# Three mixed sequence blocks: gated recurrence, rotary attention, LRU with dilated attention

A Trainium2 kernel in raw Bass, and a series of changes to it. Each change is traced through the code, then its result is given.

Each stage streams weight chunks by DMA into `raw`; ScalarE casts them, and the tensor engine multiplies them with the moving operand into the eight banks of `acc`, four banks per task. VectorE reads each task out with `read_out`, which adds the two halves of a bank, and then stores, adds a residual, convolves or gates. Between these products run the recurrence, attention, LRU and dilated-attention stages, which reuse the same banks and overlay their scratch tiles on shared SBUF. GpSimd builds most of the partial sums for the norms, and a matmul with `ones` totals them over partitions. Every order between engines is an explicit semaphore count such as `acc_free`, `z_ready` or `moving_ready`, and `drain` separates dependent instructions of one engine.

## The inputs

The reference program's inputs, by name, type and shape:

~~~text
x: float32 [1, 256, 2048]
w_in_ab: float32 [1, 2048, 7168]
hgrn_lb_table: float32 [3, 1024]
hgrn_norm_g: float32 [1, 1024]
gmlp_ln_g: float32 [1, 1024]
gmlp_ln_b: float32 [1, 1024]
gmlp_ws: float32 [1, 8, 128, 128]
gmlp_bias: float32 [1, 8, 128]
w_out_ab: float32 [1, 2048, 2048]
w_in_attn: float32 [1, 2048, 3072]
q_norm_g: float32 [1, 128]
k_norm_g: float32 [1, 128]
w_out_attn: float32 [1, 2048, 2048]
ffn_up: float32 [2, 2048, 11264]
ffn_conv_w: float32 [2, 3, 11264]
ffn_conv_b: float32 [2, 11264]
ffn_down: float32 [2, 5632, 2048]
ln1_g: float32 [2, 2048]
ln1_b: float32 [2, 2048]
ln2_g: float32 [2, 2048]
ln2_b: float32 [2, 2048]
ln_pre_g_2: float32 [1, 2048]
w_in_2: float32 [1, 2048, 18432]
conv_w_2: float32 [1, 4, 2048]
conv_b_2: float32 [1, 2048]
w_rg_2: float32 [1, 16, 128, 128]
b_rg_2: float32 [1, 2048]
w_ig_2: float32 [1, 16, 128, 128]
b_ig_2: float32 [1, 2048]
lru_lambda_2: float32 [1, 2048]
w_rnn_out_2: float32 [1, 2048, 2048]
w_attn_out_2: float32 [1, 1024, 2048]
w_o_2: float32 [1, 2048, 2048]
ln_post_g_2: float32 [1, 2048]
~~~

## The kernel

This version passes the check below. Parts that the changes do not touch are left out, as marked.

~~~python
import math
from contextlib import ExitStack
import numpy as np
import concourse.bass as bass
from concourse import mybir
from concourse.alu_op_type import AluOpType as ALU
F32 = mybir.dt.float32
F32R = mybir.dt.float32r
I32 = mybir.dt.int32
ACT = mybir.ActivationFunctionType
AX = mybir.AxisListType.X
P = 128
T = 256
DM = 2048
MT = DM // P
FF = 5632
FT = FF // P
FG = FT // 4
HT = 1024 // P
CK, CF = 4, 4
CHUNK = CK * CF * P
ALPHA = (2.0 * 2) ** 0.25
LN_EPS, RMS_EPS = 1e-5, 1e-6
SEG = 64
NSEG = T // SEG
LRU_C = 8.0
WINDOWS = ((128, 1), (512, 4), (2048, 16))
STAGES = [("mix0_in", 14, 4), ("mix0_out", 4, 4),
# ... lines 29 to 39 left out
NCHUNKS = _c
_READY = ["mix0_in", "mix0_out", "up0", "attn_in", "attn_out", "up1", "rnn_in", "rnn_out"]
# ... lines 42 to 44 left out
PARS = [("hgrn_lb_table", 3 * HT), ("hgrn_norm_g", HT), ("gmlp_ln_g", HT), ("gmlp_ln_b", HT),
# ... lines 46 to 54 left out
NPAR = _c
CONS = [("ident", P), ("seg_start", T), ("fw_mask", 4 * P), ("bw_mask", 4 * P),
# ... lines 57 to 63 left out
NCON = _c
def program(nc, d, stop=None):
    ctx = ExitStack()
    with ctx:
# ... lines 68 to 85 left out
        WSIZE = 4 * 4 * (T + 2) * 2 + 2 * 4 * 4 * T
# ... lines 87 to 95 left out
        fence = ctx.enter_context(nc.sbuf_tensor("fence", [P, (sbuf_end - nc.sbuf_base + 3) // 4], F32))
        names = [0]
        def over(start, pieces):
            out, o = [], start
            for shape in pieces:
                names[0] += 1
                out.append(place(f"over{names[0]}", shape, F32, o))
                o += (4 * int(np.prod(shape[1:])) + 31) // 32 * 32
            return out, o
        acc = ctx.enter_context(nc.psum_tensor("acc", [P, 8, 2 * T], F32))
# ... lines 106 to 110 left out
        def sem(name):
            return ctx.enter_context(nc.semaphore(name))
# ... lines 113 to 142 left out
        def col(name, i=0, n=1):
            return par[:, bass.ds(PAR0[name] + i, n)]
        def loop(eng, trips, unroll=False):
            if trips == 1 or unroll:
                yield from range(trips)
            else:
                with eng.Fori(0, trips) as i:
                    yield i
        def cast_chunk(act, n, slot):
            act.wait_ge(raw_landed[slot], 16 * (n // 2 + 1) if isinstance(n, int) else n * 8 + (16 - 8 * slot))
            if not isinstance(n, int) or n >= 2:
                act.wait_ge(chunk_used, n - 1)
            nc.scalar.activation(whi[:, slot, :], raw[:, slot, :], ACT.Copy).then_inc(weights_hi, 1)
# ... lines 156 to 159 left out
        def drive(eng, name, piece, after_task, unroll=False, mid_task=None):
            per, nch = 2, NCHUNK_OF[name]
            for i in loop(eng, NTASK[name] // per, unroll):
                for t in range(per):
                    for c in range(1, nch):
                        at_c = t * nch + c
                        n = CHUNK0[name] + i * (per * nch) + at_c
                        if not isinstance(n, int) or n + 1 < nchunks:
                            piece(eng, n + 1, (at_c + 1) % 2)
                        if c == nch - 1:
                            if not isinstance(n, int) or n + 2 < nchunks:
                                piece(eng, n + 2, at_c % 2)
                            if after_task:
                                after_task(i, t, TASK0[name] + i * per + t, n)
                        elif mid_task:
                            mid_task(i, t, c)
# ... lines 176 to 201 left out
        def x_moving(k, a, b):
            return xhl[:, k, a:b]
        def hid_moving(k, a, b):
            return hid[:, k, a:b]
        def ready_from(name):
            def ready(pe, c):
                pe.wait_ge(moving_ready, READY0[name] + c + 1)
            return ready
        def halves(bank):
            return acc[:, bank, :].rearrange("p (h n) -> p n h", h=2)
        def read_out(dst, bank):
            return nc.vector.tensor_reduce(dst, halves(bank), AX, ALU.add)
        def dve_store(first_tile):
            def after(i, t, task, n):
                nc.vector.wait_ge(chunk_used, n + 1)
                for f in range(CF):
                    o = read_out(u[:, bass.ds(first_tile + i * 8 + t * 4 + f, 1), :].squeeze(1), 4 * t + f)
                o.then_inc(acc_free, 1)
            return after
        def dve_residual(occ):
            def after(i, t, task, n):
                nc.vector.wait_ge(chunk_used, n + 1)
                for f in range(CF):
                    o = read_out(etmp[:, f, :], 4 * t + f)
                o.then_inc(acc_free, 1)
                nc.vector.drain()
                for f in range(CF):
                    zt = z[:, bass.ds(i * 8 + t * 4 + f, 1), :].squeeze(1)
                    o = nc.vector.scalar_tensor_tensor(zt, zt, ALPHA, etmp[:, f, :], ALU.mult, ALU.add)
                o.then_inc(z_ready, 1)
            return after
        def act_squares(occ, src):
            def after(i, t, task, n):
                m = 4 * occ + i * 2 + t
                if occ < 4:
                    nc.scalar.wait_ge(z_ready, m + 1)
                else:
                    nc.scalar.wait_ge(acc_free, task + 3)
                nc.scalar.wait_ge(sq_used, m)
                nc.scalar.activation(esq[:], src[:, bass.ds(i * 8 + t * 4, 4), :], ACT.Square)\
                    .then_inc(sq_ready, 1)
            return after
        def pool_sums(occ, src):
            pool = nc.gpsimd
            if occ == 4:
                pool.wait_ge(sums_ready, 5)
            elif occ == 5:
                pool.wait_ge(acc_free, TASK0["last_out"] + 3)
            else:
                pool.wait_ge(z_ready, 4 * occ + 1)
            pool.memset(zsum[:], 0.0)
            pool.drain()
            for i in loop(pool, 2):
                for t in range(2):
                    pool.wait_ge(sq_ready, 4 * occ + i * 2 + t + 1)
                    for f in range(4):
                        if src is not None:
                            pool.tensor_tensor(zsum[:, 0:T], zsum[:, 0:T],
                                               src[:, bass.ds(i * 8 + t * 4 + f, 1), :].squeeze(1), ALU.add)
                        pool.tensor_tensor(zsum[:, T:2 * T], zsum[:, T:2 * T], esq[:, f, :], ALU.add)
                        pool.drain()
                    pool.engine_nop().then_inc(sq_used, 1)
            pool.engine_nop().then_inc(partials, 1)
        def pe_sums(pe, s):
            pe.wait_ge(partials, s + 1)
            nc.tensor.matmul(acc[:, 0, :], ones[:], zsum[:], start=True, stop=True).then_inc(sums_ready, 1)
        def dve_mean_var(s, width):
            dve = nc.vector
            dve.wait_ge(sums_ready, s + 1)
            dve.tensor_scalar(mu[:], acc[:, 0, 0:T], 1.0 / width, None, ALU.mult)
            dve.drain()
# ... lines 273 to 277 left out
        def act_rstd(v, e, src=None, scale=1.0):
            act = nc.scalar
            if src is None:
                act.wait_ge(var_ready, v + 1)
                src = var[:]
            act.activation(var[:], src, ACT.Ln, bias=eps[:, e:e + 1], scale=scale)
            act.drain()
            act.activation(rstd[:], var[:], ACT.Exp, scale=-0.5).then_inc(rstd_ready, 1)
        def wide(t2, n):
            return t2.unsqueeze(1).to_broadcast([P, n, T])
# ... lines 288 to 292 left out
        def hi_part(act, q, src, dst=None):
            dst = xhl[:, 4 * q:4 * q + 4, :] if dst is None else dst
            nc.scalar.activation(dst[:, :, 0:T], src, ACT.Copy).then_inc(x_hi, 1)
# ... lines 296 to 331 left out
                def c(first, f):
                    return par[:, bass.ds(first + i * 4 + f, 1)]
# ... lines 334 to 344 left out
            def after(i, t, task, n):
                dve.wait_ge(chunk_used, n + 1)
                pad = vpad if t else gpad
                for f in range(CF):
                    o = read_out(pad[:, f, 1:T + 1], 4 * t + f)
                o.then_inc(acc_free, 1)
                dve.drain()
                done = layer * FG + i
                if t == 0:
                    dve.wait_ge(hid_ready, done)
                    conv(gpad, gconv, i, 0).then_inc(gate_conv, 1)
                else:
                    conv(vpad, vconv, i, 1).then_inc(val_conv, 1)
            return after
        def act_silu(layer):
            def after(i, t, task, n):
                if t == 0:
                    nc.scalar.wait_ge(gate_conv, layer * FG + i + 1)
                    nc.scalar.activation(gconv[:], gconv[:], ACT.Silu).then_inc(gate_silu, 1)
            return after
# ... lines 365 to 376 left out
        def hid_from(layer):
            def ready(pe, c):
                pe.wait_ge(hid_ready, layer * FG + c + 1)
            return ready
# ... lines 381 to 395 left out
        MIX_BIAS_ONES = ones[0:1, :]
        def utile(first, n, i):
            return u[:, bass.ds(i * n + first, n), :]
        def pcol(name, off=0):
            return par[:, PAR0[name] + off:PAR0[name] + off + 1]
        def segs(t3):
            return t3.rearrange("p a (s c) -> p (a s) c", c=SEG)
        kv_order = [[(a, sg) for a in range(4) for sg in ((0, 1, 2) if a < 2 else (3, 2, 1)) if sg % 2 == odd]
                    for odd in range(2)]
        def kv_place(a, sg):
            i = kv_order[sg % 2].index((a, sg))
            return acc[:, 3 + 2 * (sg % 2) + i // 4, (i % 4) * P:(i % 4 + 1) * P]
# ... lines 408 to 455 left out
        def hgrn_dve(dve):
            dve.memset(prob[:], 0.0)
            for g in loop(dve, 4):
# ... lines 459 to 490 left out
                o.then_inc(hg["cum"], 1)
                dve.wait_ge(hg["factors"], g + 1)
                dve.tensor_tensor(klast[:], klast[:], key[:], ALU.mult).then_inc(hg["klast"], 1)
                dve.tensor_tensor(kmid[:], kmid[:], key[:], ALU.mult).then_inc(hg["kmid"], 1)
                dve.wait_ge(hg["kv_ps"], g + 1)
                for j in range(3):
                    if j == 2:
                        dve.wait_ge(hg["score_ps"], g + 1)
                    for a in range(4):
                        sg = j if a < 2 else NSEG - 1 - j
                        kv = kv_place(a, sg)
                        if j == 0:
                            o = dve.tensor_copy(state[:, a, j, :], kv)
                        else:
                            o = dve.scalar_tensor_tensor(state[:, a, j, :], state[:, a, j - 1, :],
                                                         decay[:, a, sg:sg + 1], kv, ALU.mult, ALU.add)
                    if j < 2:
                        dve.drain()
                o.then_inc(hg["state"], 1)
                for dr, mask in enumerate((fwm, bwm)):
                    o = dve.copy_predicated(prob[:, 4 * dr:4 * dr + 4, :], mask[:].bitcast(I32),
                                            acc[:, 1 + dr, :].rearrange("p (a n) -> p a n", a=4))
                o.then_inc(hg["prob"], 1)
                dve.wait_ge(hg["rn"], g + 1)
                for hh in range(2):
                    dve.scalar_tensor_tensor(osq[:, hh, :], acc[:, 7, hh * T:hh * T + T],
# ... lines 517 to 519 left out
            dve.tensor_reduce(zsum[:, 0:T], u[:, V0:V0 + HT, :].rearrange("p m n -> p n m"), AX, ALU.add)
            dve.wait_ge(gm["sq"], 1)
            dve.tensor_reduce(zsum[:, T:2 * T], gm_sq[:].rearrange("p m n -> p n m"), AX, ALU.add)\
               .then_inc(partials, 1)
# ... lines 524 to 541 left out
                    a = slice(2 * dr, 2 * dr + 2)
                    pool.tensor_tensor(qmid[:, a, :], qmid[:, a, :], utile(Q0, 2, g), ALU.mult)
                    pool.tensor_tensor(qcum[:, a, :], qcum[:, a, :], utile(Q0, 2, g), ALU.mult)
                pool.drain()
                pool.engine_nop().then_inc(hg["qs"], 1)
        def hgrn_pe(pe):
            for g in loop(pe, 4):
                pe.wait_ge(hg["vin"], g + 1)
                for b in range(2):
                    for hh in range(2):
                        o = nc.tensor.transpose(acc[:, 0, (2 * b + hh) * P:(2 * b + hh + 1) * P],
                                                vin[:, hh, b * P:(b + 1) * P], ident[:])
                o.then_inc(hg["vtok_ps"], 1)
# ... lines 555 to 560 left out
                o.then_inc(hg["ktok_ps"], 1)
                pe.wait_ge(hg["ktok"], g + 1)
                pe.wait_ge(hg["vtok"], g + 1)
                for a in range(4):
                    for j in range(3):
                        sg = j if a < 2 else NSEG - 1 - j
                        rows = slice(SEG * (sg % 2), SEG * (sg % 2) + SEG)
                        o = nc.tensor.matmul(kv_place(a, sg), ktok[rows, 2 * a + sg // 2, :],
                                             vtok[rows, sg // 2, a % 2, :], start=True, stop=True)
                o.then_inc(hg["kv_ps"], 1)
                pe.wait_ge(hg["kmid"], g + 1)
                pe.wait_ge(hg["qs"], g + 1)
                for a in range(4):
                    for b in range(2):
                        i = 2 * a + b
                        o = nc.tensor.matmul(acc[:, 1 + i // 4, (i % 4) * P:(i % 4 + 1) * P],
                                             kmid[:, a, b * P:(b + 1) * P], qmid[:, a, b * P:(b + 1) * P],
                                             start=True, stop=True)
                o.then_inc(hg["score_ps"], 1)
                pe.wait_ge(hg["prob"], g + 1)
                pe.wait_ge(hg["state"], g + 1)
# ... lines 582 to 592 left out
                o.then_inc(hg["out_ps"], 1)
                pe.wait_ge(hg["sq"], g + 1)
                nc.tensor.matmul(acc[:, 0, :], ones[:], osq[:].rearrange("p a n -> p (a n)"),
                                 start=True, stop=True).then_inc(hg["ms_ps"], 1)
# ... lines 597 to 619 left out
        SCALE = float(P) ** -0.5
        NPAIR = 10
        def flat(x):
            return x.rearrange("p a n -> p (a n)")
        def attn_act(act):
            act.wait_ge(acc_free, TASK0["attn_out"] + 2)
            for i in loop(act, NPAIR // 2):
                for b in range(2):
# ... lines 628 to 632 left out
                    act.drain()
                    act.activation(r_rn[:, b], r_rn[:, b], ACT.Exp, scale=-0.5).then_inc(at_["rn"], 1)
            act.wait_ge(at_["turned"], NPAIR)
            for g in loop(act, 4):
                act.wait_ge(moving_ready, g + READY0["attn_out"])
                act.activation(q_st[:], utile(0, 4, g), ACT.Copy)
                act.activation(v_in[:], utile(20, 1, g).squeeze(1), ACT.Copy).then_inc(at_["copied"], 1)
                act.wait_ge(at_["max"], g + 1)
                for h in range(4):
                    for b in range(2):
                        i = 2 * h + b
                        o = act.activation(p_row[:, i, :], acc[:, h, b * T:(b + 1) * T], ACT.Exp,
                                           bias=mx[:, i:i + 1], scale=SCALE, accum_out=rs[:, i:i + 1])
                o.then_inc(at_["exp"], 1)
                act.wait_ge(at_["ptok_ps"], g + 1)
                for h in range(4):
# ... lines 649 to 653 left out
        def attn_dve(dve):
            dve.wait_ge(at_["con"], 48)
            for i in loop(dve, NPAIR // 2):
                for b in range(2):
                    m = i * 2 + b
                    pair = utile(2 * b, 4, i)[:, 0:2, :]
                    dve.wait_ge(at_["sq"], m + 1)
                    dve.tensor_scalar(r_g[:, b], pair, col("qk_norm_g", m), None, ALU.mult).then_inc(at_["g"], 1)
                    dve.wait_ge(at_["rot_ps"], m + 1)
                    dve.tensor_tensor(pair, acc[:, 2 + b, :].rearrange("p (a n) -> p a n", a=2),
                                      wide(sin1[:], 2), ALU.mult)
                    dve.drain()
                    dve.wait_ge(at_["cos"], m + 1)
                    dve.tensor_tensor(pair, pair, r_cos[:, b], ALU.add)
                    dve.drain()
                    dve.wait_ge(at_["rn"], m + 1)
                    dve.tensor_tensor(pair, pair, r_rn[:, b], ALU.mult).then_inc(at_["turned"], 1)
            for g in loop(dve, 4):
                dve.wait_ge(at_["vtok_ps"], g + 1)
                dve.tensor_copy(flat(v_tok[:]), acc[:, 4, 0:T]).then_inc(at_["vtok"], 1)
                dve.wait_ge(at_["score_ps"], g + 1)
                dve.tensor_reduce(mx[:], acc[:, 0:4, :].rearrange("p h (b n) -> p (h b) n", b=2), AX, ALU.max)
                dve.drain()
                dve.tensor_scalar(mx[:], mx[:], -SCALE, None, ALU.mult).then_inc(at_["max"], 1)
                dve.wait_ge(at_["exp"], g + 1)
                dve.reciprocal(rs[:], rs[:])
                dve.drain()
                dve.tensor_tensor(p_row[:], p_row[:], rs[:].unsqueeze(2).to_broadcast([P, 8, T]), ALU.mult)\
                   .then_inc(at_["prob"], 1)
                dve.wait_ge(x_hi, g + READY0["attn_out"] + 1)
                dst = xhl[:, bass.ds(g * 4, 4), :]
                dve.tensor_tensor(dst[:, :, T:2 * T], acc[:, 0:2, :].rearrange("p b (h n) -> p (b h) n", h=2),
                                  dst[:, :, 0:T].bitcast(F32), ALU.subtract).then_inc(moving_ready, 1)
        def attn_pool(pool):
            pool.wait_ge(at_["con"], 48)
            for i in loop(pool, NPAIR // 2):
                for b in range(2):
                    m = i * 2 + b
                    pool.wait_ge(at_["g"], m + 1)
                    pool.tensor_tensor(r_cos[:, b], r_g[:, b], wide(cos1[:], 2), ALU.mult).then_inc(at_["cos"], 1)
        def attn_pe(pe):
            pe.wait_ge(at_["con"], 48)
            for i in loop(pe, NPAIR // 2):
                for b in range(2):
                    m = i * 2 + b
                    pe.wait_ge(at_["sq"], m + 1)
                    nc.tensor.matmul(acc[:, b, :], ones[:], flat(r_sq[:, b]), start=True, stop=True)\
                        .then_inc(at_["ms_ps"], 1)
# ... lines 702 to 704 left out
            for g in loop(pe, 4):
# ... lines 706 to 709 left out
                for h in range(4):
                    for b in range(2):
                        o = nc.tensor.matmul(acc[:, h, b * T:(b + 1) * T], q_st[:, h, b * P:(b + 1) * P],
                                             utile(16, 1, g).squeeze(1), start=True, stop=True)
                o.then_inc(at_["score_ps"], 1)
                pe.wait_ge(at_["prob"], g + 1)
                pe.wait_ge(at_["vtok"], g + 1)
# ... lines 717 to 722 left out
                pe.wait_ge(at_["ptok"], g + 1)
                for h in range(4):
                    for sb in range(2):
                        o = nc.tensor.matmul(acc[:, h // 2, (h % 2) * T:(h % 2 + 1) * T], v_tok[:, sb, :],
                                             p_tok[:, h, sb * T:(sb + 1) * T], start=(sb == 0), stop=(sb == 1))
                o.then_inc(at_["out_ps"], 1)
            pe.wait_ge(moving_ready, READY0["attn_out"] + 4)
        XC0, R0, IG0 = MT, 2 * MT, 3 * MT
        UX0, UG0, XC0, R0, IG0 = 0, MT, 2 * MT, 3 * MT, 4 * MT
        (w_gates,), end = over(W0, [[P, 2, MT, P]])
        assert end <= W0 + WSIZE
        ru = {n: sem("ru_" + n) for n in ("con", "abs", "e", "cols", "conv", "ps", "exp", "log", "tanh", "bsq",
                                          "sqrt", "silu", "done")}
        NBR, NBI, NSP, TMP = 0, MT, 2 * MT, 3 * MT
        def rnn_act(act):
            act.wait_ge(ru["abs"], 1)
            act.activation(nrg[:, TMP:TMP + MT], nrg[:, TMP:TMP + MT], ACT.Exp, scale=-1.0).then_inc(ru["e"], 1)
            act.wait_ge(ru["cols"], 1)
            for i in loop(act, 2):
                for b in range(8):
                    m = i * 8 + b
                    act.wait_ge(ru["ps"], m + 1)
                    act.activation(u[:, bass.ds(m + R0, 1), :].squeeze(1), acc[:, b, 0:T], ACT.Exp,
                                   bias=nrg[:, bass.ds(m + NBR, 1)], scale=-1.0)
                    act.activation(u[:, bass.ds(m + IG0, 1), :].squeeze(1), acc[:, b, T:2 * T], ACT.Exp,
                                   bias=nrg[:, bass.ds(m + NBI, 1)], scale=-1.0).then_inc(ru["exp"], 1)
            for q in loop(act, 4):
                act.wait_ge(ru["log"], q + 1)
                act.activation(utile(UX0, 4, q), utile(R0, 4, q), ACT.Exp)
                act.activation(utile(R0, 4, q), utile(R0, 4, q), ACT.Tanh).then_inc(ru["tanh"], 1)
            for q in loop(act, 4):
                act.wait_ge(ru["bsq"], q + 1)
                act.activation(utile(XC0, 4, q), utile(XC0, 4, q), ACT.Sqrt, scale=-1.0).then_inc(ru["sqrt"], 1)
            for q in loop(act, 4):
                act.activation(utile(UG0, 4, q), utile(UG0, 4, q), ACT.Silu).then_inc(ru["silu"], 1)
        def rnn_dve(dve):
            lam = par[:, PAR0["lru_lambda_2"]:PAR0["lru_lambda_2"] + MT]
            c = lambda at0: nrg[:, at0:at0 + MT]
            dve.wait_ge(par_landed, 16)
            dve.scalar_tensor_tensor(c(TMP), lam, -1.0, lam, ALU.mult, ALU.max).then_inc(ru["abs"], 1)
            b = PAR0["b_rg_2"]
            dve.tensor_scalar(nrg[:, NBR:NBR + 2 * MT], par[:, b:b + 2 * MT], -1.0, None, ALU.mult)
            dve.wait_ge(ru["e"], 1)
            dve.tensor_scalar(c(NSP), c(TMP), 2.0, None, ALU.add)
            dve.drain()
            dve.reciprocal(c(NSP), c(NSP))
            dve.drain()
            dve.tensor_tensor(c(TMP), c(TMP), c(NSP), ALU.mult)
            dve.drain()
            sq, ser = u[:, 5 * MT, 0:MT], u[:, 5 * MT, MT:2 * MT]
            dve.tensor_tensor(sq, c(TMP), c(TMP), ALU.mult)
            dve.memset(ser, 1.0 / 19)
            dve.drain()
            for k in range(8, -1, -1):
                dve.tensor_tensor(ser, ser, sq, ALU.mult)
                dve.drain()
# ... lines 779 to 784 left out
            dve.drain()
            dve.tensor_scalar(c(NSP), c(TMP), -LRU_C, None, ALU.mult).then_inc(ru["cols"], 1)
            cw = PAR0["conv_w_2"]
            for i in loop(dve, MT // 4):
# ... lines 789 to 794 left out
                for s in (1, 2, 3):
# ... lines 796 to 800 left out
                    if s < 3:
                        dve.drain()
                o.then_inc(ru["conv"], 1)
            for q in loop(dve, 4):
                dve.wait_ge(ru["exp"], q * 4 + 4)
# ... lines 806 to 812 left out
                for f in range(4):
                    x = u[:, bass.ds(q * 4 + f + R0, 1), :].squeeze(1)
                    o = dve.tensor_scalar(x, x, nrg[:, bass.ds(q * 4 + f + NSP, 1)], None, ALU.mult)
                o.then_inc(ru["log"], 1)
                dve.tensor_tensor(g, g, utile(XC0, 4, q), ALU.mult)
            for q in loop(dve, 4):
                dve.wait_ge(ru["tanh"], q + 1)
                a, xq = utile(UX0, 4, q), utile(XC0, 4, q)
                dve.tensor_tensor(xq, a, a, ALU.mult)
                dve.drain()
                dve.scalar_tensor_tensor(xq, xq, 1.0, utile(R0, 4, q), ALU.add, ALU.mult).then_inc(ru["bsq"], 1)
            for q in loop(dve, 4):
                dve.wait_ge(ru["sqrt"], q + 1)
                g = utile(IG0, 4, q)
                dve.tensor_tensor(g, g, utile(XC0, 4, q), ALU.mult)
# ... lines 828 to 831 left out
                dve.drain()
                dve.wait_ge(ru["silu"], q + 1)
                dve.tensor_tensor(utile(UX0, 4, q), utile(R0, 4, q), utile(UG0, 4, q), ALU.mult)\
                   .then_inc(ru["done"], 1)
        def rnn_pe(pe):
            pe.wait_ge(ru["con"], 16)
            for m in range(MT):
                pe.wait_ge(ru["conv"], m // 4 + 1)
                if m >= 8:
                    pe.wait_ge(ru["exp"], m - 7)
                for j in range(2):
                    o = nc.tensor.matmul(acc[:, m % 8, j * T:(j + 1) * T], w_gates[:, j, m, :], u[:, XC0 + m, :],
                                         start=True, stop=True)
                o.then_inc(ru["ps"], 1)
            pe.wait_ge(ru["exp"], MT)
        QD, KD, VD, AG = 2 * MT, 2 * MT + 12, 2 * MT + 24, 2 * MT + 36
        OD = MT
        (perm2, cos2, sin2, mask0, mask1, t_cos, t_rot), end = over(
            W0, [[P, P], [P, T], [P, T], [P, 3 * P], [P, 3 * T], [P, 2, 2 * T], [P, 2, 2 * T]])
        assert end <= W0 + WSIZE
        (dq, dv), end = over(U0 + 4 * 24 * T, [[P, 3, T], [P, 3, T]])
        assert end <= U0 + 4 * 32 * T
        (dvt, dp0, dp1, dt0, dt1, dmx, drs), end = over(
            U0 + 4 * 72 * T, [[P, 6, P], [P, 3 * P], [P, 3 * T], [P, 3, P], [P, 6, P], [P, 2], [P, 2]])
        assert end <= W0
        dl = {n: sem("dl_" + n) for n in ("con", "rot_ps", "cos", "turned", "copied", "vtok_ps", "vtok", "score_ps",
                                          "max", "exp", "prob", "ptok_ps", "ptok", "out_ps", "out", "silu", "gated",
                                          "o_done")}
        def dil_act(hf):
            def run(act):
                act.wait_ge(dl["turned"], 12 * hf + 12)
                for h in loop(act, 4):
                    n = h + 4 * hf
# ... lines 865 to 874 left out
                    act.activation(dp1[:], dp1[:], ACT.Exp, bias=dmx[:, 1:2], accum_out=drs[:, 1:2])\
                       .then_inc(dl["exp"], 1)
                    act.wait_ge(dl["ptok_ps"], n + 1)
                    act.activation(flat(dt0[:]), acc[:, 5, 0:3 * P], ACT.Copy)
# ... lines 879 to 882 left out
        def dil_dve(hf):
            def run(dve):
                dve.wait_ge(dl["con"], 80)
                for i in loop(dve, 6):
                    for b in range(2):
                        m = i * 2 + b + 12 * hf
                        pair = utile(QD + 2 * b, 4, i)[:, 0:2, :]
                        dve.wait_ge(dl["rot_ps"], m + 1)
                        dve.tensor_tensor(t_rot[:, b, :].rearrange("p (a n) -> p a n", a=2),
                                          acc[:, b, :].rearrange("p (a n) -> p a n", a=2), wide(sin2[:], 2), ALU.mult)
                        dve.drain()
                        dve.wait_ge(dl["cos"], m + 1)
                        dve.tensor_tensor(pair, t_rot[:, b, :].rearrange("p (a n) -> p a n", a=2),
                                          t_cos[:, b, :].rearrange("p (a n) -> p a n", a=2), ALU.add)\
                           .then_inc(dl["turned"], 1)
                for h in loop(dve, 4):
                    n = h + 4 * hf
                    dve.wait_ge(dl["score_ps"], n + 1)
                    dve.scalar_tensor_tensor(dp0[:], acc[:, 0, 0:3 * P], SCALE, mask0[:], ALU.mult, ALU.add)
                    dve.scalar_tensor_tensor(dp1[:, 0:2 * T], acc[:, 1, :], SCALE, mask1[:, 0:2 * T],
# ... lines 903 to 909 left out
                    dve.tensor_scalar(dmx[:], dmx[:], -1.0, None, ALU.mult).then_inc(dl["max"], 1)
                    dve.wait_ge(dl["exp"], n + 1)
                    dve.reciprocal(drs[:], drs[:])
                    dve.drain()
# ... lines 914 to 916 left out
                    dve.tensor_copy(u[:, bass.ds(h + OD + 4 * hf, 1), :].squeeze(1), acc[:, 3, 0:T])\
                       .then_inc(dl["out"], 1)
                dve.wait_ge(dl["silu"], hf + 1)
                dve.drain()
                o = u[:, OD + 4 * hf:OD + 4 * hf + 4, :]
                dve.tensor_tensor(o, o, u[:, AG:AG + 4, :], ALU.mult).then_inc(dl["gated"], 1)
            return run
        def dil_pool(hf):
            def run(pool):
                pool.wait_ge(dl["con"], 80)
# ... lines 927 to 936 left out
        def dil_pe(hf):
            def run(pe):
# ... lines 939 to 945 left out
                for h in loop(pe, 4):
# ... lines 947 to 954 left out
                    for g in range(3):
# ... lines 956 to 958 left out
                        o = nc.tensor.matmul(acc[:, 1 + g // 2, (g % 2) * T:(g % 2 + 1) * T], dq[:, g, P:2 * P], k,
                                             start=True, stop=True)
                    o.then_inc(dl["score_ps"], 1)
                    pe.wait_ge(dl["prob"], n + 1)
                    for g in range(3):
# ... lines 964 to 970 left out
                    for g in range(3):
                        nc.tensor.matmul(acc[:, 3, 0:P], dvt[:, 2 * g, :], dt0[:, g, :], start=(g == 0), stop=(g == 2))
                    for i in range(6):
                        o = nc.tensor.matmul(acc[:, 3, P:2 * P], dvt[:, i, :], dt1[:, i, :],
                                             start=(i == 0), stop=(i == 5))
                    o.then_inc(dl["out_ps"], 1)
                pe.wait_ge(dl["out"], 4 * hf + 4)
            return run
        pre_norm = sem("pre_norm")
        pre_scaled = sem("pre_scaled")
        gates_sig = sem("gates_sig")
        merged = sem("merged")
        fin = sem("fin")
        def pre_act(act):
            act.wait_ge(sums_ready, 6)
            act_rstd(5, 1, acc[:, 0, T:2 * T], 1.0 / DM)
            for q in range(4):
# ... lines 988 to 991 left out
                hi_part(act, q, u[:, 4 * q:4 * q + 4, :])
            act.dma_start(w_gates[:], d["w_gates"]).then_inc(ru["con"], 16)
        def pre_dve(dve):
            dve.wait_ge(rstd_ready, 6)
# ... lines 996 to 1001 left out
        def gates_act(act):
            act.wait_ge(acc_free, TASK0["rnn_out"] + 2)
            for q in range(4):
                hi_part(act, q, u[:, UX0 + 4 * q:UX0 + 4 * q + 4, :])
# ... lines 1006 to 1013 left out
            for q in range(2):
                lo_part(dve, q, u[:, OD + 4 * q:OD + 4 * q + 4, :], READY0["dil_out"] + q + 1,
                        hid[:, FT - HT + 4 * q:FT - HT + 4 * q + 4, :])
        def dve_gated(which):
            def after(i, t, task, n):
                dve = nc.vector
                dve.drain()
                dve.wait_ge(chunk_used, n + 1)
                if which == 0:
                    dve.wait_ge(gates_sig, i * 2 + t + 1)
                else:
                    dve.wait_ge(gates_sig, i * 2 + t + 5)
                for f in range(CF):
                    o = read_out(etmp[:, f, :], 4 * t + f)
                o.then_inc(acc_free, 1)
                dve.drain()
                first = utile(32, 8, i)[:, 4 * t:4 * t + 4, :]
                own = utile(48, 8, i)[:, 4 * t:4 * t + 4, :] if which else first
                o = dve.tensor_tensor(own, own, etmp[:], ALU.mult)
                if which:
                    dve.drain()
                    o = dve.tensor_tensor(first, first, own, ALU.add)
                    o.then_inc(merged, 1)
            return after
# ... lines 1038 to 1041 left out
        def merge_dve(dve):
            for q in range(4):
                lo_part(dve, q, u[:, 32 + 4 * q:36 + 4 * q, :], READY0["last_out"] + q + 1)
        def dve_last(i, t, task, n):
            nc.vector.wait_ge(chunk_used, n + 1)
            for f in range(CF):
                o = read_out(u[:, bass.ds(i * 8 + t * 4 + f, 1), :].squeeze(1), 4 * t + f)
                if f == CF - 1:
                    o.then_inc(acc_free, 1)
        def final_act(act):
            act.wait_ge(sums_ready, 7)
            act_rstd(6, 1, acc[:, 0, T:2 * T], 1.0 / DM)
        def final_dve(dve):
            dve.wait_ge(rstd_ready, 7)
            for q in range(4):
                uq = u[:, 4 * q:4 * q + 4, :]
                dve.tensor_tensor(uq, uq, wide(rstd[:], 4), ALU.mult)
                dve.drain()
                for m in range(4 * q, 4 * q + 4):
                    o = dve.scalar_tensor_tensor(z[:, m, :], u[:, m, :], pcol("ln_post_g_2", m), z[:, m, :],
                                                 ALU.mult, ALU.add)
                o.then_inc(out_ready, 1)
        from functools import partial
        FIRST_TILE = {"mix0_in": 0, "attn_in": 0, "rnn_in": 0, "half0": QD, "half1": QD, "gates": 2 * MT}
        LNS = {"mix0_out": (0, "ln1", 0, "up0"), "down0": (1, "ln2", 0, "attn_in"),
               "attn_out": (2, "ln1", 1, "up1"), "down1": (3, "ln2", 1, None)}
        @block.sync
        def _(sp):
            wd = d["weights"]
            for n in range(2):
                sp.dma_start(raw[:, n, :], wd[n]).then_inc(raw_landed[n], 16)
            with sp.Fori(1, nchunks // 2) as i:
                for s in range(2):
                    sp.wait_ge(weights_split, i * 2 + s - 1)
                    sp.dma_start(raw[:, s, :], wd[bass.ds(i * 2 + s, 1)].squeeze(0)).then_inc(raw_landed[s], 16)
            for q in range(4):
                if stop is None:
                    sp.wait_ge(out_ready, q + 1)
                elif q == 0:
                    sp.wait_ge(out_ready, 1)
                sp.dma_start(d["out"][:, 4 * q:4 * q + 4, :], (z if stop is None or stop in LNS else u)
                             [:, 4 * q:4 * q + 4, :]).then_inc(out_stored, 16)
            if stop is not None and "dbg" in d:
                sp.dma_start(d["dbg"], u[:, 0:d["dbg"].shape[1], :]).then_inc(out_stored, 16)
                sp.wait_ge(out_stored, 80)
            else:
                sp.wait_ge(out_stored, 64)
        @block.gpsimd
        def _(pool):
            for name in on:
                if name in LNS:
                    pool_sums(LNS[name][0], z)
                elif name.startswith("up"):
                    pool_hidden(int(name[2]))
                elif name == "mix0_in":
                    hgrn_pool(pool)
                elif name == "attn_in":
                    attn_pool(pool)
                elif name.startswith("half"):
                    dil_pool(int(name[4]))(pool)
                elif name == "last_out":
                    pool_sums(5, None)
                if name == "down1":
                    pool_sums(4, None)
        @block.scalar
        def _(act):
            act.dma_start(z[:], d["x"]).then_inc(x_landed, 16)
            act.dma_start(par[:], d["par"]).then_inc(par_landed, 16)
            def con(dst, name, n, s):
                dst = dst if len(dst.shape) == 2 else flat(dst)
                act.dma_start(dst, d["con"][:, CON0[name]:CON0[name] + n]).then_inc(s, 16)
            for dst, name, n in ((ident[:], "ident", P), (seg1[:], "seg_start", T), (fwm[:], "fw_mask", 4 * P),
                                 (bwm[:], "bw_mask", 4 * P)):
                con(dst, name, n, con_landed)
            act.dma_start(gm_ws[:], d["gmlp_ws"]).then_inc(con_landed, 16)
            act.dma_start(gm_bias[0:1, :], d["gmlp_bias"]).then_inc(con_landed, 16)
            act.wait_ge(x_landed, 16)
            for q in range(4):
                hi_part(act, q, z[:, 4 * q:4 * q + 4, :])
            cast_chunk(act, 0, 0)
            cast_chunk(act, 1, 1)
            act.wait_ge(par_landed, 16)
            for name in on:
                end = name in (stop, STAGES[-1][0])
                if name in LNS:
                    occ, ln, layer, nxt = LNS[name]
                    drive(act, name, cast_chunk, act_squares(occ, z), unroll=end)
                    act_rstd(1 + occ, 0)
                    act_affine(4 * occ, ln + "_g", ln + "_b", nxt, layer * MT)
                    if name == "down0":
                        for dst, cn, n in ((perm1[:], "rope1_perm", P), (cos1[:], "rope1_cos", T),
                                           (sin1[:], "rope1_sin", T)):
                            con(dst, cn, n, at_["con"])
                    if name == "down1":
                        pre_act(act)
                elif name.startswith("up"):
                    drive(act, name, cast_chunk, act_silu(int(name[2])), unroll=end)
                elif name == "last_out":
                    drive(act, name, cast_chunk, act_squares(5, u), unroll=end)
                    final_act(act)
                else:
                    drive(act, name, cast_chunk, None, unroll=end)
                if name == "mix0_in":
                    hgrn_act(act)
                elif name == "attn_in":
                    attn_act(act)
                elif name == "rnn_in":
                    rnn_act(act)
                    act.wait_ge(ru["ps"], MT)
                    for dst, cn, n in ((perm2[:], "rope2_perm", P), (cos2[:], "rope2_cos", T),
                                       (sin2[:], "rope2_sin", T), (mask0[:], "dil_mask0", 3 * P),
                                       (mask1[:], "dil_mask1", 3 * T)):
                        con(dst, cn, n, dl["con"])
                elif name.startswith("half"):
                    dil_act(int(name[4]))(act)
                elif name == "gates":
                    gates_act(act)
                elif name == "dil_out":
                    merge_act(act)
# ... lines 1161 to 1230 left out
        def _(pe):
            for name in on:
                if name in ("down0", "down1"):
                    multiply(pe, name, hid_moving, hid_from(int(name[4])))
                elif name == "dil_out":
                    multiply(pe, name, lambda k, a, b: hid[:, FT - HT + k, a:b], ready_from(name))
                elif name in ("half0", "half1", "gates"):
                    multiply(pe, name, x_moving)
                else:
                    multiply(pe, name, x_moving, ready_from(name))
                if name in LNS:
                    pe_sums(pe, 1 + LNS[name][0])
                    if name == "down1":
                        pe_sums(pe, 5)
                elif name == "mix0_in":
                    pe.wait_ge(con_landed, 96)
                    hgrn_pe(pe)
                elif name == "attn_in":
                    attn_pe(pe)
                elif name == "rnn_in":
                    rnn_pe(pe)
                elif name.startswith("half"):
                    dil_pe(int(name[4]))(pe)
                elif name == "last_out":
                    pe_sums(pe, 6)
def constants():
    out = np.zeros((P, NCON), np.float32)
    p, t = np.arange(P), np.arange(T)
    def put(name, a):
        a = np.asarray(a, np.float32).reshape(P, -1)
        out[:, CON0[name]:CON0[name] + a.shape[1]] = a
    put("ident", np.eye(P))
    put("seg_start", np.tile((t % SEG != 0), (P, 1)))
    same = p[:, None] // SEG == p[None, :] // SEG
    put("fw_mask", np.tile(same & (p[:, None] <= p[None, :]), (1, 4)))
    put("bw_mask", np.tile(same & (p[:, None] >= p[None, :]), (1, 4)))
# ... lines 1267 to 1284 left out
    def mask(queries, keys):
        gap = queries[:, None] - keys[None, :]
        return [np.where((gap >= 0) & (gap <= w) & (gap % dil == 0), 0.0, -1e30) for w, dil in WINDOWS]
# ... lines 1288 to 1294 left out
def kernel(**inputs):
# ... lines 1296 to 1300 left out
    def half(h):
        return [first + 2 * g + h for first in (8, 14, 20) for g in range(3)] + [26 + h]
# ... lines 1303 to 1308 left out
    def by_feature(x):
        return np.ascontiguousarray(x.reshape(T, MT, P).transpose(2, 1, 0))
# ... lines 1311 to 1323 left out
    d = {k: nc.dram_tensor(k + "_dram", v.shape, F32, kind="ExternalInput").ap() for k, v in arrays.items()}
    d["out"] = nc.dram_tensor("out_dram", (P, MT, T), F32, kind="ExternalOutput").ap()
# ... lines 1326 to 1330 left out
~~~

## The check

Each version is built for the chip and then run in the instruction-level simulator with its race detector on. The run must end, and the outputs must be finite and agree with the reference within bounds. A version can fail by a data race (a PSUM bank conflict among them), a semaphore race, a deadlock, NaN or inf, wrong values, a read of memory that it has not written, or a refusal by the build. The simulator fills memory that was never written with NaN and refuses most reads of bytes that still belong to an earlier tile.

## Change 1, to the kernel above

~~~diff
--- before.py
+++ after.py
@@ -233,10 +233,7 @@
         def act_squares(occ, src):
             def after(i, t, task, n):
                 m = 4 * occ + i * 2 + t
-                if occ < 4:
-                    nc.scalar.wait_ge(z_ready, m + 1)
-                else:
-                    nc.scalar.wait_ge(acc_free, task + 3)
+                nc.scalar.wait_ge(z_ready, (m if occ < 4 else m - 4) + 1)
                 nc.scalar.wait_ge(sq_used, m)
                 nc.scalar.activation(esq[:], src[:, bass.ds(i * 8 + t * 4, 4), :], ACT.Square)\
                     .then_inc(sq_ready, 1)
@@ -245,10 +242,8 @@
             pool = nc.gpsimd
             if occ == 4:
                 pool.wait_ge(sums_ready, 5)
-            elif occ == 5:
-                pool.wait_ge(acc_free, TASK0["last_out"] + 3)
             else:
-                pool.wait_ge(z_ready, 4 * occ + 1)
+                pool.wait_ge(z_ready, 4 * min(occ, 4) + 1)
             pool.memset(zsum[:], 0.0)
             pool.drain()
             for i in loop(pool, 2):
@@ -847,7 +842,7 @@
         QD, KD, VD, AG = 2 * MT, 2 * MT + 12, 2 * MT + 24, 2 * MT + 36
         OD = MT
         (perm2, cos2, sin2, mask0, mask1, t_cos, t_rot), end = over(
-            W0, [[P, P], [P, T], [P, T], [P, 3 * P], [P, 3 * T], [P, 2, 2 * T], [P, 2, 2 * T]])
+            W0, [[P, P], [P, T], [P, T], [P, 3 * P], [P, 3 * T], [P, 2, 2 * T], [P, 2 * T]])
         assert end <= W0 + WSIZE
         (dq, dv), end = over(U0 + 4 * 24 * T, [[P, 3, T], [P, 3, T]])
         assert end <= U0 + 4 * 32 * T
@@ -888,11 +883,11 @@
                         m = i * 2 + b + 12 * hf
                         pair = utile(QD + 2 * b, 4, i)[:, 0:2, :]
                         dve.wait_ge(dl["rot_ps"], m + 1)
-                        dve.tensor_tensor(t_rot[:, b, :].rearrange("p (a n) -> p a n", a=2),
+                        dve.tensor_tensor(t_rot[:].rearrange("p (a n) -> p a n", a=2),
                                           acc[:, b, :].rearrange("p (a n) -> p a n", a=2), wide(sin2[:], 2), ALU.mult)
                         dve.drain()
                         dve.wait_ge(dl["cos"], m + 1)
-                        dve.tensor_tensor(pair, t_rot[:, b, :].rearrange("p (a n) -> p a n", a=2),
+                        dve.tensor_tensor(pair, t_rot[:].rearrange("p (a n) -> p a n", a=2),
                                           t_cos[:, b, :].rearrange("p (a n) -> p a n", a=2), ALU.add)\
                            .then_inc(dl["turned"], 1)
                 for h in loop(dve, 4):
@@ -1017,7 +1012,6 @@
         def dve_gated(which):
             def after(i, t, task, n):
                 dve = nc.vector
-                dve.drain()
                 dve.wait_ge(chunk_used, n + 1)
                 if which == 0:
                     dve.wait_ge(gates_sig, i * 2 + t + 1)
@@ -1047,7 +1041,7 @@
             for f in range(CF):
                 o = read_out(u[:, bass.ds(i * 8 + t * 4 + f, 1), :].squeeze(1), 4 * t + f)
                 if f == CF - 1:
-                    o.then_inc(acc_free, 1)
+                    o.then_inc(z_ready, 1)
         def final_act(act):
             act.wait_ge(sums_ready, 7)
             act_rstd(6, 1, acc[:, 0, T:2 * T], 1.0 / DM)
~~~

The last_out read-out in dve_last now increments z_ready instead of acc_free, with act_squares and pool_sums waiting on z_ready to match; t_rot shrinks to one buffer and dve_gated loses its first drain. Two things are to be checked: whether the multiply for last_out gets every acc_free count it waits for, and whether z_ready stands at exactly 16 before dve_last's first increment.

`dve_last` no longer raises `acc_free`, and the wait inside `multiply` is not printed. That stage runs after the halves, whose tiles at `OD` feed `dil_out`, so it cannot be met first. For `z_ready`, `dve_residual` adds one per task, four tasks in each of the four `LNS` stages, 16 in all. `act_squares(5, u)` then waits for 17 to 20 and `pool_sums(5, None)` for 17, so that numbering holds.

What decides is `t_rot`, now `[P, 2 * T]` and shared by both values of `b` in `dil_dve`. For `b` 0 the multiply writes its 512 columns, `dve.drain()` follows, and the add reads them. For `b` 1 the multiply overwrites the same columns. Between that add and this write stands only `dve.wait_ge(dl["rot_ps"], m + 1)`, a count of rotation products from the tensor engine. The drain comes after the write.

The write is therefore unordered against the read: a data race.

Verdict: it fails with a data race.

Result: the version failed with a data race.

~~~text
RaceCondition: Single-core race (core 0)
WRITE(over57_119) without proper synchronization with prior op READ(over57_119) which is DVE instruction #1923, but this WRITE is only synchronized with DVE instructions through #1922.
Prior Instruction I-5858 : DVE TensorTensor out=[dt.float32@u_tiles_55_set:R[DVE_tmp_5867][[22528, 128], [1, 512]]] in=[dt.float32@over57_119_set:[[512, 128], [1, 512]], dt.float32@over56_118_set:[[1024, 128], [1, 512]]] op=AluOpType.add  update:S[dl_turned]++1
Current Instruction I-5872 : DVE TensorTensor wait:S[dl_rot_ps]>=R[DVE_tmp_5869] out=[dt.float32@over57_119_set:[[512, 128], [1, 512]]] in=[dt.float32@acc_set+512:[[4096, 128], [1, 512]], dt.float32@over53_115_set:[[256, 128], [0, 2], [1, 256]]] op=AluOpType.mult 
~~~

## Change 2, to the kernel above

~~~diff
--- before.py
+++ after.py
@@ -233,22 +233,14 @@
         def act_squares(occ, src):
             def after(i, t, task, n):
                 m = 4 * occ + i * 2 + t
-                if occ < 4:
-                    nc.scalar.wait_ge(z_ready, m + 1)
-                else:
-                    nc.scalar.wait_ge(acc_free, task + 3)
+                nc.scalar.wait_ge(z_ready, m + 1)
                 nc.scalar.wait_ge(sq_used, m)
                 nc.scalar.activation(esq[:], src[:, bass.ds(i * 8 + t * 4, 4), :], ACT.Square)\
                     .then_inc(sq_ready, 1)
             return after
         def pool_sums(occ, src):
             pool = nc.gpsimd
-            if occ == 4:
-                pool.wait_ge(sums_ready, 5)
-            elif occ == 5:
-                pool.wait_ge(acc_free, TASK0["last_out"] + 3)
-            else:
-                pool.wait_ge(z_ready, 4 * occ + 1)
+            pool.wait_ge(z_ready, 4 * occ + 1)
             pool.memset(zsum[:], 0.0)
             pool.drain()
             for i in loop(pool, 2):
@@ -726,7 +718,6 @@
                         o = nc.tensor.matmul(acc[:, h // 2, (h % 2) * T:(h % 2 + 1) * T], v_tok[:, sb, :],
                                              p_tok[:, h, sb * T:(sb + 1) * T], start=(sb == 0), stop=(sb == 1))
                 o.then_inc(at_["out_ps"], 1)
-            pe.wait_ge(moving_ready, READY0["attn_out"] + 4)
         XC0, R0, IG0 = MT, 2 * MT, 3 * MT
         UX0, UG0, XC0, R0, IG0 = 0, MT, 2 * MT, 3 * MT, 4 * MT
         (w_gates,), end = over(W0, [[P, 2, MT, P]])
@@ -769,7 +760,7 @@
             dve.drain()
             dve.tensor_tensor(c(TMP), c(TMP), c(NSP), ALU.mult)
             dve.drain()
-            sq, ser = u[:, 5 * MT, 0:MT], u[:, 5 * MT, MT:2 * MT]
+            sq, ser = mu[:, 0:MT], mu[:, MT:2 * MT]
             dve.tensor_tensor(sq, c(TMP), c(TMP), ALU.mult)
             dve.memset(ser, 1.0 / 19)
             dve.drain()
@@ -843,11 +834,10 @@
                     o = nc.tensor.matmul(acc[:, m % 8, j * T:(j + 1) * T], w_gates[:, j, m, :], u[:, XC0 + m, :],
                                          start=True, stop=True)
                 o.then_inc(ru["ps"], 1)
-            pe.wait_ge(ru["exp"], MT)
         QD, KD, VD, AG = 2 * MT, 2 * MT + 12, 2 * MT + 24, 2 * MT + 36
         OD = MT
         (perm2, cos2, sin2, mask0, mask1, t_cos, t_rot), end = over(
-            W0, [[P, P], [P, T], [P, T], [P, 3 * P], [P, 3 * T], [P, 2, 2 * T], [P, 2, 2 * T]])
+            W0, [[P, P], [P, T], [P, T], [P, 3 * P], [P, 3 * T], [P, 2, 2 * T], [P, 2 * T]])
         assert end <= W0 + WSIZE
         (dq, dv), end = over(U0 + 4 * 24 * T, [[P, 3, T], [P, 3, T]])
         assert end <= U0 + 4 * 32 * T
@@ -888,11 +878,11 @@
                         m = i * 2 + b + 12 * hf
                         pair = utile(QD + 2 * b, 4, i)[:, 0:2, :]
                         dve.wait_ge(dl["rot_ps"], m + 1)
-                        dve.tensor_tensor(t_rot[:, b, :].rearrange("p (a n) -> p a n", a=2),
+                        dve.tensor_tensor(t_rot[:].rearrange("p (a n) -> p a n", a=2),
                                           acc[:, b, :].rearrange("p (a n) -> p a n", a=2), wide(sin2[:], 2), ALU.mult)
                         dve.drain()
                         dve.wait_ge(dl["cos"], m + 1)
-                        dve.tensor_tensor(pair, t_rot[:, b, :].rearrange("p (a n) -> p a n", a=2),
+                        dve.tensor_tensor(pair, t_rot[:].rearrange("p (a n) -> p a n", a=2),
                                           t_cos[:, b, :].rearrange("p (a n) -> p a n", a=2), ALU.add)\
                            .then_inc(dl["turned"], 1)
                 for h in loop(dve, 4):
@@ -974,7 +964,6 @@
                         o = nc.tensor.matmul(acc[:, 3, P:2 * P], dvt[:, i, :], dt1[:, i, :],
                                              start=(i == 0), stop=(i == 5))
                     o.then_inc(dl["out_ps"], 1)
-                pe.wait_ge(dl["out"], 4 * hf + 4)
             return run
         pre_norm = sem("pre_norm")
         pre_scaled = sem("pre_scaled")
@@ -1017,7 +1006,6 @@
         def dve_gated(which):
             def after(i, t, task, n):
                 dve = nc.vector
-                dve.drain()
                 dve.wait_ge(chunk_used, n + 1)
                 if which == 0:
                     dve.wait_ge(gates_sig, i * 2 + t + 1)
@@ -1047,7 +1035,7 @@
             for f in range(CF):
                 o = read_out(u[:, bass.ds(i * 8 + t * 4 + f, 1), :].squeeze(1), 4 * t + f)
                 if f == CF - 1:
-                    o.then_inc(acc_free, 1)
+                    o.then_inc(z_ready, 1)
         def final_act(act):
             act.wait_ge(sums_ready, 7)
             act_rstd(6, 1, acc[:, 0, T:2 * T], 1.0 / DM)
@@ -1082,10 +1070,9 @@
                 sp.dma_start(d["out"][:, 4 * q:4 * q + 4, :], (z if stop is None or stop in LNS else u)
                              [:, 4 * q:4 * q + 4, :]).then_inc(out_stored, 16)
             if stop is not None and "dbg" in d:
-                sp.dma_start(d["dbg"], u[:, 0:d["dbg"].shape[1], :]).then_inc(out_stored, 16)
+                sp.dma_start(d["dbg"], u[:]).then_inc(out_stored, 16)
                 sp.wait_ge(out_stored, 80)
-            else:
-                sp.wait_ge(out_stored, 64)
+            sp.wait_ge(out_stored, 64)
         @block.gpsimd
         def _(pool):
             for name in on:
~~~

The squares and sums now wait on z_ready, which dve_last increments; three closing waits on the tensor engine go, t_rot halves, sq and ser move into mu, and a drain and the debug store change. Two things are to be checked: whether z_ready can reach 17 while pool_sums(4, None) waits, and whether acc banks are fully read before the next multiply overwrites them.

`pool_sums(4, None)` now opens with `pool.wait_ge(z_ready, 4 * occ + 1)`, 17. The four `LNS` stages give 16, and the next increment is in `dve_last`. The tensor engine reaches `last_out` only past `pe_sums(pe, 5)`, which needs `partials` 6, raised at the end of that same `pool_sums`. The circle is closed: a deadlock, but at the end of `down1`.

`attn_out` comes before `down1`. `attn_pe` ends with group 3's output in banks 0 and 1. ScalarE copies its high part, counted in `x_hi`, and VectorE subtracts that from `acc[:, 0:2, :]`, raising `moving_ready`. The deleted `pe.wait_ge(moving_ready, READY0["attn_out"] + 4)` waited for the fourth subtraction. What stays is `ready_from`: chunk 0 asks for `READY0["attn_out"] + 1`, already reached by group 0.

Task 0 of `attn_out` fills banks 0 to 3, so the tensor engine writes bank 0 with nothing ordering it against ScalarE's read of group 3. The Trainium skill's PSUM page counts two engines on one bank and quadrant as a collision, so the race is real and is met first.

Verdict: it fails with a data race.

Result: the version failed with a data race.

~~~text
PsumBankConflict: PSUM bank conflict (core 0): Activation READ(acc) and the earlier PE WRITE(acc) both use PSUM bank 0, partitions 0-31, and nothing orders them: the earlier instruction is PE instruction #7722 and engine Activation is only synchronized with PE instructions through #7715. Two engines may not access one 2048-byte PSUM bank within the same 32-partition quadrant at the same time, reads included and whether or not their bytes overlap (here partitions 0-127 on PE and 0-127 on Activation): the bank is one single-ported RAM per partition and the hardware does not arbitrate. On trn2 the NEFF runs to completion and NRT reports TRAINIUM_NC_ERROR_TYPE_PSUM_COLLISION (NRT_EXEC_COMPLETED_WITH_ERR, code 1004), a colliding read can return corrupted data and a colliding Activation or DVE write is mostly dropped; measured for every pairing of a PE write, an Activation read or write and a DVE read or write in one block, clean across quadrants and across banks. Order the two with a semaphore wait, or put them on different banks. (neuron-cc's scheduler fences such pairs, in a pass concourse does not run; Tile serializes the accesses to each PSUM bank.)
[cut]
~~~

## Change 3, to the kernel above

~~~diff
--- before.py
+++ after.py
@@ -494,11 +494,9 @@
                 dve.tensor_tensor(kmid[:], kmid[:], key[:], ALU.mult).then_inc(hg["kmid"], 1)
                 dve.wait_ge(hg["kv_ps"], g + 1)
                 for j in range(3):
-                    if j == 2:
-                        dve.wait_ge(hg["score_ps"], g + 1)
                     for a in range(4):
                         sg = j if a < 2 else NSEG - 1 - j
-                        kv = kv_place(a, sg)
+                        kv = acc[:, 3 + a, j * P:(j + 1) * P]
                         if j == 0:
                             o = dve.tensor_copy(state[:, a, j, :], kv)
                         else:
@@ -507,6 +505,7 @@
                     if j < 2:
                         dve.drain()
                 o.then_inc(hg["state"], 1)
+                dve.wait_ge(hg["score_ps"], g + 1)
                 for dr, mask in enumerate((fwm, bwm)):
                     o = dve.copy_predicated(prob[:, 4 * dr:4 * dr + 4, :], mask[:].bitcast(I32),
                                             acc[:, 1 + dr, :].rearrange("p (a n) -> p a n", a=4))
@@ -545,6 +544,7 @@
                 pool.drain()
                 pool.engine_nop().then_inc(hg["qs"], 1)
         def hgrn_pe(pe):
+            pe.wait_ge(con_landed, 16)
             for g in loop(pe, 4):
                 pe.wait_ge(hg["vin"], g + 1)
                 for b in range(2):
~~~

The state loop in hgrn_dve now reads key-value products from bank 3 + a of acc, its score_ps wait moves below the loop, and hgrn_pe gains a con_landed wait. Two things are to be checked: whether the slices hgrn_dve reads are those hgrn_pe fills through kv_place, and whether score_ps still covers every copy_predicated read of acc banks 1 and 2.

`hgrn_pe` still writes through `kv_place`. Its even list is (0,0), (0,2), (1,0), (1,2), (2,2), (3,2): four products in bank 3 and two in bank 4. Its odd list is (0,1), (1,1), (2,3), (2,1), (3,3), (3,1): four in bank 5 and two in bank 6. `hgrn_dve` now reads `acc[:, 3 + a, j * P:(j + 1) * P]`. For `a` 0, `j` 1 it needs segment 1 and finds (0,2). For `a` 1, `j` 0 it needs (1,0) and finds (2,2).

Only (0,0) and (3,3) are met at the right slice, two of twelve. For `a` 1 and 3, `j` 2 reads columns 256 to 383 of banks 4 and 6, where no key-value product lies. The Trainium skill's PSUM page says that bytes a matmul does not write keep their old data, and here that is what the multiply for `mix0_in` wrote through `acc`, so these reads raise nothing by themselves.

`dve.wait_ge(hg["score_ps"], g + 1)` still precedes both `copy_predicated` reads of banks 1 and 2, and the scores wait for `kmid` and `qs`, not for `state`. Order holds; the recurrent `state` is built from the wrong products, so the output values are wrong.

Verdict: it gives wrong values.

Result: the version gave wrong values.

~~~text
output 0 (1, 256, 2048): relative error 1.666e-01 (under 2e-2 is asked for); farthest at (0, 192, 1297): 12.44905948638916 for 4.026559829711914
~~~

## Change 4, to the kernel above

~~~diff
--- before.py
+++ after.py
@@ -233,22 +233,14 @@
         def act_squares(occ, src):
             def after(i, t, task, n):
                 m = 4 * occ + i * 2 + t
-                if occ < 4:
-                    nc.scalar.wait_ge(z_ready, m + 1)
-                else:
-                    nc.scalar.wait_ge(acc_free, task + 3)
+                nc.scalar.wait_ge(z_ready, m + 1)
                 nc.scalar.wait_ge(sq_used, m)
                 nc.scalar.activation(esq[:], src[:, bass.ds(i * 8 + t * 4, 4), :], ACT.Square)\
                     .then_inc(sq_ready, 1)
             return after
         def pool_sums(occ, src):
             pool = nc.gpsimd
-            if occ == 4:
-                pool.wait_ge(sums_ready, 5)
-            elif occ == 5:
-                pool.wait_ge(acc_free, TASK0["last_out"] + 3)
-            else:
-                pool.wait_ge(z_ready, 4 * occ + 1)
+            pool.wait_ge(z_ready, 4 * occ + 1)
             pool.memset(zsum[:], 0.0)
             pool.drain()
             for i in loop(pool, 2):
@@ -769,7 +761,7 @@
             dve.drain()
             dve.tensor_tensor(c(TMP), c(TMP), c(NSP), ALU.mult)
             dve.drain()
-            sq, ser = u[:, 5 * MT, 0:MT], u[:, 5 * MT, MT:2 * MT]
+            sq, ser = mu[:, 0:MT], mu[:, MT:2 * MT]
             dve.tensor_tensor(sq, c(TMP), c(TMP), ALU.mult)
             dve.memset(ser, 1.0 / 19)
             dve.drain()
@@ -847,7 +839,7 @@
         QD, KD, VD, AG = 2 * MT, 2 * MT + 12, 2 * MT + 24, 2 * MT + 36
         OD = MT
         (perm2, cos2, sin2, mask0, mask1, t_cos, t_rot), end = over(
-            W0, [[P, P], [P, T], [P, T], [P, 3 * P], [P, 3 * T], [P, 2, 2 * T], [P, 2, 2 * T]])
+            W0, [[P, P], [P, T], [P, T], [P, 3 * P], [P, 3 * T], [P, 2, 2 * T], [P, 2 * T]])
         assert end <= W0 + WSIZE
         (dq, dv), end = over(U0 + 4 * 24 * T, [[P, 3, T], [P, 3, T]])
         assert end <= U0 + 4 * 32 * T
@@ -888,11 +880,11 @@
                         m = i * 2 + b + 12 * hf
                         pair = utile(QD + 2 * b, 4, i)[:, 0:2, :]
                         dve.wait_ge(dl["rot_ps"], m + 1)
-                        dve.tensor_tensor(t_rot[:, b, :].rearrange("p (a n) -> p a n", a=2),
+                        dve.tensor_tensor(t_rot[:].rearrange("p (a n) -> p a n", a=2),
                                           acc[:, b, :].rearrange("p (a n) -> p a n", a=2), wide(sin2[:], 2), ALU.mult)
                         dve.drain()
                         dve.wait_ge(dl["cos"], m + 1)
-                        dve.tensor_tensor(pair, t_rot[:, b, :].rearrange("p (a n) -> p a n", a=2),
+                        dve.tensor_tensor(pair, t_rot[:].rearrange("p (a n) -> p a n", a=2),
                                           t_cos[:, b, :].rearrange("p (a n) -> p a n", a=2), ALU.add)\
                            .then_inc(dl["turned"], 1)
                 for h in loop(dve, 4):
@@ -1017,7 +1009,6 @@
         def dve_gated(which):
             def after(i, t, task, n):
                 dve = nc.vector
-                dve.drain()
                 dve.wait_ge(chunk_used, n + 1)
                 if which == 0:
                     dve.wait_ge(gates_sig, i * 2 + t + 1)
@@ -1047,7 +1038,7 @@
             for f in range(CF):
                 o = read_out(u[:, bass.ds(i * 8 + t * 4 + f, 1), :].squeeze(1), 4 * t + f)
                 if f == CF - 1:
-                    o.then_inc(acc_free, 1)
+                    o.then_inc(z_ready, 1)
         def final_act(act):
             act.wait_ge(sums_ready, 7)
             act_rstd(6, 1, acc[:, 0, T:2 * T], 1.0 / DM)
~~~

The squares and sums now wait on z_ready by occurrence, dve_last increments z_ready instead of acc_free, sq and ser move into mu, t_rot becomes one buffer, and dve_gated loses its first drain. Two things are to be checked: whether the multiply for last_out receives the acc_free counts it needs, and whether z_ready reaches 17 without work that depends on pool_sums(4, None).

`dve_last` drops its `acc_free` increment, and the wait in `multiply` that could miss it is not printed. It belongs to `last_out`, the stage after which `pe_sums(pe, 6)` runs, so it lies behind everything in `down1`.

For `z_ready`, `dve_residual` adds one per task: four tasks in each of the four `LNS` stages, 16. `down1` is the last of them. GpSimd then calls `pool_sums(4, None)`, whose first wait is now `pool.wait_ge(z_ready, 4 * occ + 1)`, 17. The seventeenth increment is `dve_last`'s, in `last_out`, and it follows a wait on `chunk_used`, which needs the tensor engine.

The tensor engine ends `down1` in `pe_sums(pe, 5)`, waiting for `partials` 6. The norm of the gating unit and occurrences 0 to 3 give five; the sixth is the last line of the waiting `pool_sums`. With no matmul there, `sums_ready` stays below 6, `pre_act` cannot raise `rstd_ready` to 6, and `pre_dve` holds VectorE. The circle is closed. The shared `t_rot` is a further fault, an undrained overwrite, but the half stages are never reached.

Verdict: it deadlocks.

Result: the version deadlocked.

~~~text
DeadlockException: Deadlock detected!
simulate(): machine quiescent with 23 timeline(s) still parked — deadlock:
  core 0 I-10098: parked on DeviceAcquire { device: Engine { engine: PE, component: WAIT_STAGE }, role: OTHER, parts: DeviceParts { mask: 65535, mode: 0 } }
  core 0 I-10098: parked on SemWait { wait: SyncWait { sync_type: semaphore, id: 117, ant_name: Some("partials"), wait_mode: sem_ge_imm, wait_value: Some(6), wait_reg: None }, receive_overhead_ns: 29 }
  core 0 I-10100: parked on DeviceAcquire { device: Engine { engine: PE, component: WAIT_STAGE }, role: OTHER, parts: DeviceParts { mask: 65535, mode: 0 } }
  core 0 I-12313: parked on SemWait { wait: SyncWait { sync_type: semaphore, id: 103, ant_name: Some("weights_split"), wait_mode: sem_ge_reg, wait_value: None, wait_reg: Some("SP_tmp_140") }, receive_overhead_ns: 0 }
[cut]
~~~
